# A change to a kernel

A Trainium2 kernel in Tile. Each change is traced through the code before it is run; then its result is given, and at the end why.

## The inputs

From the reference program:

~~~python
D_MODEL = 2048
BATCH = 1
SEQ = 256
DEPTH = 1
N_MEM = 256
LRU_WIDTH = D_MODEL
LRU_BLOCKS = 16
LRU_BLOCK_DIM = LRU_WIDTH // LRU_BLOCKS
CONV_WIDTH = 4
LRU_C = 8.0
HEAD_DIM = 128
N_Q_HEADS = 16
N_KV_HEADS = 4
Q_GROUP = N_Q_HEADS // N_KV_HEADS
WINDOW = 128
BLOCK = 128
N_X_HEADS = 4
X_HEAD_DIM = D_MODEL // N_X_HEADS
D_FF = 4 * D_MODEL
N_BRANCH = 3
ROPE_THETA = 10000.0
EPS = 1e-6
SPLITS = (LRU_WIDTH, LRU_WIDTH, N_Q_HEADS * HEAD_DIM, N_KV_HEADS * HEAD_DIM,
          N_KV_HEADS * HEAD_DIM, N_X_HEADS * X_HEAD_DIM, N_BRANCH * D_MODEL)
kernel_name = 'hybrid_rglru_swa_memxattn_block'
~~~

The reference program's inputs, by name, type and shape:

~~~text
x: float32 [1, 256, 2048]
mem: float32 [1, 256, 2048]
positions: int32 [1, 256]
norm_mix_pre: float32 [1, 2048]
norm_mix_post: float32 [1, 2048]
norm_mem: float32 [1, 2048]
w_in: float32 [1, 2048, 15360]
b_gate: float32 [1, 6144]
conv_w: float32 [1, 4, 2048]
conv_b: float32 [1, 2048]
wr_f: float32 [1, 16, 128, 128]
br_f: float32 [1, 16, 128]
wi_f: float32 [1, 16, 128, 128]
bi_f: float32 [1, 16, 128]
lam_f: float32 [1, 2048]
wr_b: float32 [1, 16, 128, 128]
br_b: float32 [1, 16, 128]
wi_b: float32 [1, 16, 128, 128]
bi_b: float32 [1, 16, 128]
lam_b: float32 [1, 2048]
attn_sink: float32 [1, 16]
w_mem_kv: float32 [1, 2048, 4096]
w_br_lru: float32 [1, 2048, 2048]
w_br_attn: float32 [1, 2048, 2048]
w_br_mem: float32 [1, 2048, 2048]
w_out: float32 [1, 2048, 2048]
norm_mlp_pre: float32 [1, 2048]
norm_mlp_post: float32 [1, 2048]
w_up: float32 [1, 2048, 8192]
w_down: float32 [1, 8192, 2048]
~~~

## The kernel

This version passes the check below. Parts that the changes do not touch are left out, as marked.

~~~python
from collections import deque
from contextlib import ExitStack
import concourse.bass as bass
import concourse.tile as tile
from concourse import mybir
from concourse.masks import make_identity
F32 = mybir.dt.float32
F32R = mybir.dt.float32r
BF16 = mybir.dt.bfloat16
I32 = mybir.dt.int32
AF = mybir.ActivationFunctionType
ALU = mybir.AluOpType
AX = mybir.AxisListType
P = 128
S = 256
D = 2048
KT = D // P
HALF = KT * P // 2
NFF = 4
NCH = 344
NPAGE = 29
EPS = 1e-6
MAGIC = 12582912.0
INV_2PI_NUM = 15915494309189533576888376337251436203445964574046
INV_2PI_DEN = 10 ** 50
TWO_PI = 6.2831850051879883
VEC = {}
def _vec_layout():
    at = 0
    for name, n in (
        ("norm_mix_pre", 16), ("norm_mix_post", 16), ("norm_mem", 16), ("norm_mlp_pre", 16),
        ("norm_mlp_post", 16), ("b_gate", 48), ("conv_w", 64), ("conv_b", 16), ("br_f", 16),
        ("bi_f", 16), ("br_b", 16), ("bi_b", 16), ("lam_f", 16), ("lam_b", 16),
    ):
        VEC[name] = at
        at += n
    return at
NVEC = _vec_layout()
def _pieces(bits, count):
    from fractions import Fraction
    rest = Fraction(INV_2PI_NUM, INV_2PI_DEN)
    out = []
    for _ in range(count):
        e = 0
        while abs(rest) * Fraction(2) ** e < 1:
            e += 1
        scale = Fraction(2) ** (e + bits - 1)
        c = Fraction(round(rest * scale)) / scale
        out.append(float(c))
        rest -= c
    return out
class Body:
    def __init__(self, tc, ctx, io):
        self.tc, self.nc, self.io = tc, tc.nc, io
        ec = ctx.enter_context
        self.const = ec(tc.tile_pool(name="const", bufs=1))
        self.wraw = ec(tc.tile_pool(name="wraw", bufs=5))
        self.wsp = ec(tc.tile_pool(name="wsp", bufs=4))
        self.pages = ec(tc.tile_pool(name="pages", bufs=NPAGE))
        self.tmp = ec(tc.tile_pool(name="tmp", bufs=6))
        self.small = ec(tc.tile_pool(name="small", bufs=6))
        self.pmm = ec(tc.tile_pool(name="pmm", bufs=4, space=bass.MemoryType.PSUM))
        self.psc = ec(tc.tile_pool(name="psc", bufs=2, space=bass.MemoryType.PSUM))
        self.ptp = ec(tc.tile_pool(name="ptp", bufs=1, space=bass.MemoryType.PSUM))
        self.pav = ec(tc.tile_pool(name="pav", bufs=1, space=bass.MemoryType.PSUM))
        self.plan = []
        self.held = {}
        self.bg = deque()
    def page_fp(self, name):
        return self.pages.tile([P, 4, S], F32, tag="pg", name=name)
    def page_act(self, name):
        return self.pages.tile([P, 2, 2 * S], F32R, tag="pg", name=name)
    def act(self, name):
        return [None] * 8, name
    def t1(self, name="t1", bufs=None):
        return self.tmp.tile([P, S], F32, tag="t1", name=name)
    def pump(self, n=1):
        for _ in range(n):
            if self.bg:
                self.bg.popleft()()
    def flush(self):
        while self.bg:
            self.bg.popleft()()
    def part(self, src, hi, lo):
        nc = self.nc
        raw = self.wraw.tile([P, HALF], F32, tag="raw", name="raw")
        nc.sync.dma_start(raw, src)
        nc.scalar.activation(hi, raw, AF.Copy)
        nc.vector.tensor_tensor(lo, raw, hi.bitcast(F32), op=ALU.subtract)
    def emit(self, c, h):
        if c >= NCH or (c, h) in self.held:
            return
        wh = self.wsp.tile([P, HALF], F32R, tag="wh", name="wh")
        wl = self.wsp.tile([P, HALF], F32R, tag="wl", name="wl")
        self.part(self.io["wall"][c][:, h * HALF:(h + 1) * HALF], wh, wl)
        self.held[c, h] = (wh, wl)
    def ahead(self):
        for h in range(2):
            self.emit(len(self.plan), h)
    def chunk(self, spec):
        c = len(self.plan)
        self.plan.append(spec)
        for h in range(2):
            self.emit(c, h)
        return [self.held.pop((c, h)) for h in range(2)]
    def mm(self, ps, w, act, k):
        nc = self.nc
        wh, wl = (x[:, (k % 8) * P:(k % 8 + 1) * P] for x in w[k // 8])
        a = act[k // 2][:, k % 2, :]
        if k == KT - 1:
            nc.tensor.matmul(ps[:, S:], wl, a[:, :S], start=False, stop=False)
            nc.tensor.matmul(ps, wh, a, start=False, stop=True)
        else:
            nc.tensor.matmul(ps, wh, a, start=(k == 0), stop=False)
            nc.tensor.matmul(ps[:, S:], wl, a[:, :S], start=False, stop=False)
    def proj(self, act, spec):
        w = self.chunk(spec)
        ps = self.pmm.tile([P, 2 * S], F32, tag="mm", name="ps")
        for k in range(KT):
            self.mm(ps, w, act, k)
        self.ahead()
        return ps
    def proj2(self, act, specs):
        c = len(self.plan)
        for h in range(2):
            for i in range(2):
                self.emit(c + i, h)
        w = [self.chunk(s) for s in specs]
        ps = [self.pmm.tile([P, 2 * S], F32, tag="mm", name="ps") for _ in range(2)]
        for k in range(KT):
            for i in range(2):
                self.mm(ps[i], w[i], act, k)
        self.ahead()
        return ps
    def proj_one(self, act, spec):
        nc = self.nc
        w = self.chunk(spec)
        ps = self.pmm.tile([P, 2 * S], F32, tag="mm", name="ps")
        o = ps[:, :S]
        for k in range(KT):
            wh, wl = (x[:, (k % 8) * P:(k % 8 + 1) * P] for x in w[k // 8])
            a = act[k // 2][:, k % 2, :]
            nc.tensor.matmul(o, wh, a[:, :S], start=(k == 0), stop=False)
            nc.tensor.matmul(o, wh, a[:, S:], start=False, stop=False)
            nc.tensor.matmul(o, wl, a[:, :S], start=False, stop=(k == KT - 1))
        self.ahead()
        return o
    def proj_tok(self, act, specs, pump=2):
        nc = self.nc
        pst = [self.pmm.tile([P, 512], F32, tag="mm", name="pst") for _ in range(2)]
        for ci, spec in enumerate(specs):
            w = self.chunk(spec)
            for kk in range(4):
                k = ci * 4 + kk
                wh, wl = (x[:, (kk % 2) * 512:(kk % 2 + 1) * 512] for x in w[kk // 2])
                a = act[k // 2][:, k % 2, :]
                for t in range(2):
                    xh = a[:, t * P:(t + 1) * P]
                    xl = a[:, S + t * P:S + (t + 1) * P]
                    nc.tensor.matmul(pst[t], xh, wh, start=(k == 0), stop=False)
                    nc.tensor.matmul(pst[t], xh, wl, start=False, stop=False)
                    nc.tensor.matmul(pst[t], xl, wh, start=False, stop=(k == KT - 1))
            self.ahead()
            self.pump(pump)
        return pst
    def ysum(self, ps, out, r=None):
        t = self.t1("evac")
        self.nc.scalar.activation(t, ps[:, S:2 * S], AF.Copy)
        self.nc.vector.tensor_tensor(out, ps[:, :S], t, op=ALU.add)
        if r is not None:
            self.nc.gpsimd.tensor_tensor(out, out, r, op=ALU.mult)
    def split(self, src, hi, lo):
        self.nc.scalar.activation(hi, src, AF.Copy)
        self.nc.vector.tensor_tensor(lo, src, hi.bitcast(F32), op=ALU.subtract)
    def hl(self, act, t):
        a = act[t // 2]
        return a[:, t % 2, :S], a[:, t % 2, S:]
    def v(self, name, i):
        at = VEC[name] + i
        return self.vec[:, at:at + 1]
    def setup(self):
        nc, io = self.nc, self.io
        c = self.const
        self.vec = c.tile([P, NVEC], F32, name="vec")
        nc.sync.dma_start(self.vec, io["vec"])
        self.ones = c.tile([P, P], F32, name="ones")
        nc.gpsimd.memset(self.ones, 1.0)
        self.eps = c.tile([P, 1], F32, name="eps")
        nc.gpsimd.memset(self.eps, EPS)
        self.sink = c.tile([P, 16], F32, name="sink")
        self.nsink = c.tile([P, 16], F32, name="nsink")
        self.pos = c.tile([P, S], I32, name="pos")
        self.freq = c.tile([P, 1], F32, name="freq")
        self.cos2 = c.tile([P, 2, S], F32, name="cos2")
        self.sin2 = c.tile([P, 2, S], F32, name="sin2")
        self.rate = c.tile([P, 2, 32], F32, name="rate")
    def setup_rest(self):
        nc, io = self.nc, self.io
        c = self.const
        nc.sync.dma_start(self.sink, io["sink"])
        nc.sync.dma_start(self.pos, io["pos"])
        nc.sync.dma_start(self.freq, io["freq"])
        nc.vector.tensor_scalar(self.nsink, self.sink, -1.0, None, op0=ALU.mult)
        self.ident = c.tile([P, P], F32, name="ident")
        make_identity(nc, self.ident)
        self.identb = c.tile([P, P], BF16, name="identb")
        make_identity(nc, self.identb)
        self.masks = []
        for t in range(2):
            m = c.tile([P, P], BF16, name=f"mask{t}")
            nc.gpsimd.memset(m, 0.0)
            sgn = 1 if t == 0 else -1
            nc.gpsimd.affine_select(
                out=m, in_=m, compare_op=ALU.is_ge, fill=-1e30, base=0,
                pattern=[[-sgn, P]], channel_multiplier=sgn,
            )
            self.masks.append(m)
    def rates(self):
        nc = self.nc
        at = VEC["lam_f"]
        lam = self.vec[:, at:at + 32]
        def sm(name):
            return self.const.tile([P, 32], F32, name=name)
        nl, al, z, d, s, s2, p, q = (sm(f"rt_{i}") for i in range(8))
        nc.vector.tensor_scalar(nl, lam, -1.0, None, op0=ALU.mult)
        nc.vector.tensor_tensor(al, lam, nl, op=ALU.max)
        nc.scalar.activation(z, al, AF.Exp, scale=-1.0)
        nc.vector.tensor_scalar(d, z, 2.0, None, op0=ALU.add)
        nc.vector.reciprocal(d, d)
        nc.vector.tensor_tensor(s, z, d, op=ALU.mult)
        nc.vector.tensor_tensor(s2, s, s, op=ALU.mult)
        nc.vector.tensor_scalar(p, s2, 1.0 / 17, None, op0=ALU.mult)
        for k in range(7, 0, -1):
            nc.vector.scalar_tensor_tensor(p, p, 1.0 / (2 * k + 1), s2, op0=ALU.add, op1=ALU.mult)
        nc.vector.scalar_tensor_tensor(q, p, 1.0, s, op0=ALU.add, op1=ALU.mult)
        nc.vector.tensor_scalar(nl, nl, 0.0, None, op0=ALU.max)
        nc.vector.scalar_tensor_tensor(q, q, 2.0, nl, op0=ALU.mult, op1=ALU.add)
        nc.vector.tensor_scalar(self.rate[:, 0, :], q, 8.0, None, op0=ALU.mult)
        nc.vector.tensor_scalar(self.rate[:, 1, :], q, -8.0, None, op0=ALU.mult)
    def rotary(self):
        nc = self.nc
        V = nc.vector
        pg = self.page_fp("rot4")
        ang, lo, n, acc = (pg[:, i, :] for i in range(4))
        hi = self.page_act("roth")[:, 0, :S]
        V.tensor_copy(ang, self.pos)
        V.tensor_scalar(ang, ang, self.freq[:, 0:1], None, op0=ALU.mult)
        V.tensor_copy(hi, ang)
        V.tensor_tensor(lo, ang, hi.bitcast(F32), op=ALU.subtract)
        hif = hi.bitcast(F32)
        c = _pieces(12, 5)
        first = True
        for src, whole, direct in ((hif, c[:3], c[3:]), (lo, c[:2], c[2:4])):
            for x in whole:
                V.tensor_scalar(n, src, x, MAGIC, op0=ALU.mult, op1=ALU.add)
                V.tensor_scalar(n, n, -MAGIC, None, op0=ALU.add)
                if first:
                    V.scalar_tensor_tensor(acc, src, x, n, op0=ALU.mult, op1=ALU.subtract)
                    first = False
                else:
                    V.scalar_tensor_tensor(n, src, x, n, op0=ALU.mult, op1=ALU.subtract)
                    V.tensor_tensor(acc, acc, n, op=ALU.add)
            for x in direct:
                V.scalar_tensor_tensor(acc, src, x, acc, op0=ALU.mult, op1=ALU.add)
        for out, shift in ((self.sin2, 0.0), (self.cos2, 0.25)):
            if shift:
                V.tensor_scalar(acc, acc, shift, None, op0=ALU.add)
            V.tensor_scalar(n, acc, MAGIC, None, op0=ALU.add)
            V.tensor_scalar(n, n, -MAGIC, None, op0=ALU.add)
            V.tensor_tensor(acc, acc, n, op=ALU.subtract)
            nc.scalar.activation(n, acc, AF.Sin, scale=TWO_PI)
            for i in range(2):
                V.tensor_tensor(out[:, i, :], n, self.rx, op=ALU.mult)
    def rstd(self, ps_half, name, bufs=1):
        nc = self.nc
        r = self.tmp.tile([P, S], F32, tag=name, name=name, bufs=bufs)
        nc.scalar.activation(r, ps_half, AF.Sqrt, scale=1.0 / D, bias=self.eps[:, 0:1])
        nc.vector.reciprocal(r, r)
        return r
    def bsum(self, *accs):
        ps = self.psc.tile([P, 2 * S], F32, tag="sc", name="bs")
        for i, a in enumerate(accs):
            self.nc.tensor.matmul(ps[:, :S], self.ones, a, start=(i == 0), stop=(i == len(accs) - 1))
        return ps[:, :S]
    def pair_sq(self, eng, accs, key, y):
        if key not in accs:
            pg = self.page_fp("sq" + key)
            accs[key], accs[key, "t"] = pg[:, 0:2, :], pg[:, 2:4, :]
            eng.tensor_tensor(accs[key], y, y, op=ALU.mult)
        else:
            sq, t = accs[key], accs[key, "t"]
            eng.tensor_tensor(t, y, y, op=ALU.mult)
            eng.tensor_tensor(sq, sq, t, op=ALU.add)
    def square_into(self, acc, y, first):
        nc = self.nc
        if first:
            nc.gpsimd.tensor_tensor(acc, y, y, op=ALU.mult)
        else:
            t = self.t1("sqr")
            nc.gpsimd.tensor_tensor(t, y, y, op=ALU.mult)
            nc.gpsimd.tensor_tensor(acc, acc, t, op=ALU.add)
    def scaled_split(self, src, gcol, hi, lo):
        self.nc.scalar.activation(hi, src, AF.Identity, scale=gcol)
        self.nc.vector.scalar_tensor_tensor(lo, src, gcol, hi.bitcast(F32), op0=ALU.mult, op1=ALU.subtract)
    def by_token(self, r, name):
        nc = self.nc
        col = self.const.tile([P, 2], F32, name=name)
        for t in range(2):
            ps = self.psc.tile([P, 2 * S], F32, tag="sc", name="rt")
            nc.tensor.transpose(ps[:, :P], r[:, t * P:(t + 1) * P], self.ident)
            nc.vector.tensor_copy(col[:, t:t + 1], ps[:, 0:1])
        return col
    def first_act(self):
        nc = self.nc
        hm, accs = [], {}
        pages = [self.page_fp("xp") for _ in range(4)]
        for i in range(8):
            xp = pages[i // 2][:, 2 * (i % 2):2 * (i % 2) + 2, :]
            nc.sync.dma_start(xp, self.io["xT"][:, 2 * i:2 * i + 2, :])
            if i in (0, 1):
                self.emit(i, 0)
            hm.append(self.page_act("hm"))
            for j in range(2):
                self.scaled_split(xp[:, j, :], self.v("norm_mix_pre", 2 * i + j), *self.hl(hm, 2 * i + j))
        for c in range(2):
            self.emit(c, 1)
        for i in range(8):
            xp = pages[i // 2][:, 2 * (i % 2):2 * (i % 2) + 2, :]
            if i < 4:
                self.pair_sq(nc.gpsimd, accs, "p", xp)
            else:
                self.pair_sq(nc.vector, accs, "d", xp)
        self.accs = accs
        return hm
    def pair_rstd(self, accs, name):
        p, d = accs["p"], accs["d"]
        return self.rstd(self.bsum(p[:, 0, :], p[:, 1, :], d[:, 0, :], d[:, 1, :]), name)
    def mem_tasks(self, mn):
        nc = self.nc
        accs, box = {}, {}
        def load(g):
            def go():
                box[g] = self.page_fp("mp")
                nc.sync.dma_start(box[g], self.io["memT"][:, 4 * g:4 * g + 4, :])
                for i in range(2):
                    self.pair_sq(nc.gpsimd, accs, "p", box[g][:, 2 * i:2 * i + 2, :])
            return go
        def norm(k):
            def go():
                if k % 2 == 0:
                    mn.append(self.page_act("mn"))
                self.scaled_split(box[k // 4][:, k % 4, :], self.v("norm_mem", k), *self.hl(mn, k))
            return go
        def stat():
            p = accs["p"]
            self.rm = self.rstd(self.bsum(p[:, 0, :], p[:, 1, :]), "rm")
            self.rmcol = self.by_token(self.rm, "rmcol")
        out = []
        for g in range(4):
            out.append(load(g))
            out += [norm(4 * g + i) for i in range(4)]
        return out + [stat]
    def lru_group(self, g, hm, ylru, pump):
        nc = self.nc
        xrp = self.tmp.tile([P, 4, 260], F32, tag="xrp", name="xrp", bufs=1)
        nc.gpsimd.memset(xrp[:, :, 0:1], 0.0)
        nc.gpsimd.memset(xrp[:, :, S + 1:S + 3], 0.0)
        xc = self.page_fp("xc")
        xca = [self.page_act("xca") for _ in range(2)]
        gl = self.page_fp("gl")
        def conv(b):
            n = 4 * g + b
            o = xc[:, b, :]
            nc.vector.tensor_scalar(o, xrp[:, b, 0:S], self.v("conv_w", n), self.v("conv_b", n),
                                    op0=ALU.mult, op1=ALU.add)
            for j in range(1, 4):
                nc.vector.scalar_tensor_tensor(o, xrp[:, b, j:j + S], self.v("conv_w", 16 * j + n), o,
                                               op0=ALU.mult, op1=ALU.add)
            self.split(o, *self.hl(xca, b))
        b0 = 0
        if g == 0:
            pss = self.proj2(hm, [("F", "w_in", b * P) for b in range(2)])
            self.rx = self.pair_rstd(self.accs, "rx")
            for b in range(2):
                self.ysum(pss[b], xrp[:, b, 1:S + 1], self.rx)
                conv(b)
            self.startup()
            self.pump(pump)
            b0 = 2
        for b in range(b0, 4):
            ps = self.proj(hm, ("F", "w_in", (4 * g + b) * P))
            self.ysum(ps, xrp[:, b, 1:S + 1], self.rx)
            conv(b)
            self.pump(pump)
        for b in range(4):
            ps = self.proj(hm, ("F", "w_in", D + (4 * g + b) * P))
            self.ysum(ps, gl[:, b, :], self.rx)
            self.pump(pump)
        rp = [self.page_fp("rp") for _ in range(2)]
        ip = [self.page_fp("ip") for _ in range(2)]
        tt = nc.gpsimd.tensor_tensor
        box = {}
        def gate_weights(i):
            def go():
                pair = [self.pages.tile([P, HALF], F32R, tag="pg", name="gw") for _ in range(2)]
                self.part(self.io["wgate"][g][:, i * HALF:(i + 1) * HALF], *pair)
                box["w", i] = pair
            return go
        def gates(b, d):
            def go():
                n = 4 * g + b
                gh, gw = box["w", b // 2]
                xh, xl = self.hl(xca, b)
                ps = self.psc.tile([P, 2, S], F32, tag="sc", name="gps")
                for m in range(2):
                    at = (b % 2) * 512 + (2 * d + m) * P
                    wh, wl = gh[:, at:at + P], gw[:, at:at + P]
                    nc.tensor.matmul(ps[:, m, :], wh, xh, start=True, stop=False)
                    nc.tensor.matmul(ps[:, m, :], wh, xl, start=False, stop=False)
                    nc.tensor.matmul(ps[:, m, :], wl, xh, start=False, stop=True)
                sfx = "fb"[d]
                nc.scalar.activation(rp[d][:, b, :], ps[:, 0, :], AF.Sigmoid, bias=self.v("br_" + sfx, n))
                nc.scalar.activation(ip[d][:, b, :], ps[:, 1, :], AF.Sigmoid, bias=self.v("bi_" + sfx, n))
            return go
        def decay(d, b):
            def go():
                if b == 0:
                    box["T", d] = self.page_fp("T")
                    tt(ip[d], ip[d], xc, op=ALU.mult)
                T = box["T", d]
                at = 16 * d + 4 * g + b
                nc.scalar.activation(T[:, b, :], rp[d][:, b, :], AF.Tanh, scale=self.rate[:, 0, at:at + 1])
                nc.scalar.activation(rp[d][:, b, :], rp[d][:, b, :], AF.Exp, scale=self.rate[:, 1, at:at + 1])
            return go
        def beta(d):
            def go():
                a2 = self.page_fp("a2")
                tt(a2, rp[d], rp[d], op=ALU.mult)
                T = box["T", d]
                nc.vector.scalar_tensor_tensor(T, a2, 1.0, T, op0=ALU.add, op1=ALU.mult)
            return go
        def root(d):
            def go():
                T = box["T", d]
                nc.scalar.activation(T, T, AF.Sqrt)
                tt(ip[d], ip[d], T, op=ALU.mult)
            return go
        def gelu():
            nc.scalar.activation(gl, gl, AF.Gelu_apprx_tanh)
        def scan(d, b):
            def go():
                a, u, h = rp[d][:, b, :], ip[d][:, b, :], box["T", d][:, b, :]
                if d:
                    a, u, h = a[:, S - 1::-1], u[:, S - 1::-1], h[:, S - 1::-1]
                nc.vector.tensor_tensor_scan(h, a, u, 0.0, op0=ALU.mult, op1=ALU.add)
            return go
        def merge(b2):
            def go():
                s = slice(2 * b2, 2 * b2 + 2)
                tf, tb = box["T", 0], box["T", 1]
                tt(tf[:, s, :], tf[:, s, :], tb[:, s, :], op=ALU.add)
                nc.vector.tensor_tensor(gl[:, s, :], gl[:, s, :], tf[:, s, :], op=ALU.mult)
                pg = self.page_act("ylru")
                ylru.append(pg)
                self.split(gl[:, s, :], pg[:, :, :S], pg[:, :, S:])
            return go
        for i in range(2):
            self.bg.append(gate_weights(i))
            self.bg.extend(gates(b, d) for b in (2 * i, 2 * i + 1) for d in range(2))
        self.bg.extend(decay(d, b) for d in range(2) for b in range(4))
        self.bg.extend([beta(0), beta(1), root(0), root(1), gelu])
        for b in range(4):
            self.bg.extend([scan(0, b), scan(1, b)])
        self.bg.extend([merge(0), merge(1)])
    def rope_pair(self, act, specs):
        nc = self.nc
        ab = self.tmp.tile([P, 2, S], F32, tag="ab", name="ab", bufs=2)
        for i, spec in enumerate(specs):
            ps = self.proj(act, spec)
            self.ysum(ps, ab[:, i, :])
            self.pump(4)
        c2 = self.tmp.tile([P, 2, S], F32, tag="c2", name="c2", bufs=1)
        nc.gpsimd.tensor_tensor(c2, ab, self.cos2, op=ALU.mult)
        nc.gpsimd.tensor_tensor(ab, ab, self.sin2, op=ALU.mult)
        nc.gpsimd.tensor_tensor(c2[:, 0, :], c2[:, 0, :], ab[:, 1, :], op=ALU.subtract)
        nc.gpsimd.tensor_tensor(c2[:, 1, :], c2[:, 1, :], ab[:, 0, :], op=ALU.add)
        pg = self.page_act("rot")
        self.split(c2, pg[:, :, :S], pg[:, :, S:])
        return pg
    def softmax(self, ps, scale, head=None):
        nc = self.nc
        sm = self.small
        mx = sm.tile([P, 2], F32, tag="mx", name="mx")
        nc.vector.reduce_max(mx, ps, axis=AX.X)
        if head is None:
            nc.vector.tensor_scalar(mx, mx, -scale, None, op0=ALU.mult)
        else:
            nc.vector.tensor_scalar(mx, mx, -scale, self.nsink[:, head:head + 1], op0=ALU.mult, op1=ALU.min)
        pr = self.tmp.tile([P, 2, S], F32, tag="pr", name="pr", bufs=3)
        den = sm.tile([P, 2], F32, tag="den", name="den")
        for t in range(2):
            nc.scalar.activation(pr[:, t, :], ps[:, t, :], AF.Exp, bias=mx[:, t:t + 1], scale=scale,
                                 accum_out=den[:, t:t + 1])
        if head is not None:
            es = sm.tile([P, 2], F32, tag="es", name="es")
            nc.scalar.activation(es, mx, AF.Exp, bias=self.sink[:, head:head + 1], scale=1.0)
            nc.vector.tensor_tensor(den, den, es, op=ALU.add)
        nc.vector.reciprocal(den, den)
        for t in range(2):
            nc.vector.tensor_scalar(pr[:, t, :], pr[:, t, :], den[:, t:t + 1], None, op0=ALU.mult)
        return pr
    def p_transposed(self, pr):
        nc = self.nc
        tp = self.ptp.tile([P, 2, S], F32, tag="tp", name="tp")
# ... lines 515 to 517 left out
        pt = self.page_act("pt")
# ... lines 519 to 521 left out
    def attend(self, pt, vh, vl, at, hi, lo):
        nc = self.nc
        av = self.pav.tile([P, 2 * S], F32, tag="av", name="av")
        for kt in range(2):
            wh, wl = vh[:, kt, at:at + P], vl[:, kt, at:at + P]
            nc.tensor.matmul(av[:, :S], wh, pt[:, kt, :S], start=(kt == 0), stop=False)
            nc.tensor.matmul(av[:, :S], wh, pt[:, kt, S:], start=False, stop=False)
            nc.tensor.matmul(av[:, :S], wl, pt[:, kt, :S], start=False, stop=(kt == 1))
        nc.scalar.activation(hi, av[:, :S], AF.Copy)
        nc.vector.tensor_tensor(lo, av[:, :S], hi.bitcast(F32), op=ALU.subtract)
    def tok_split(self, pst, col, names):
        nc = self.nc
        vh = self.pages.tile([P, 2, 512], F32R, tag="pg", name=names[0])
        vl = self.pages.tile([P, 2, 512], F32R, tag="pg", name=names[1])
        for t in range(2):
            r = col[:, t:t + 1]
            nc.scalar.activation(vh[:, t, :], pst[t], AF.Identity, scale=r)
            nc.vector.scalar_tensor_tensor(vl[:, t, :], pst[t], r, vh[:, t, :].bitcast(F32),
                                           op0=ALU.mult, op1=ALU.subtract)
        return vh, vl
    def head_tasks(self, head, qa, sub, ka, vh, vl, yattn):
        nc = self.nc
        rows = slice(64 * sub, 64 * sub + 64)
        kv = head // 4
        box = {}
        def scores():
            ps = self.psc.tile([P, 2, S], F32, tag="sc", name="sc")
            for t in range(2):
                o = ps[:, t, :]
                far = ps[:, t, (1 - t) * P:(2 - t) * P]
                for part in range(2):
                    qh = qa[rows, part, t * P:(t + 1) * P]
                    ql = qa[rows, part, S + t * P:S + (t + 1) * P]
                    kh, kl = ka[rows, part, :S], ka[rows, part, S:]
                    nc.tensor.matmul(o, qh, kh, start=(part == 0), stop=False)
                    if part == 0:
                        nc.tensor.matmul(far, self.identb, self.masks[t], start=False, stop=False)
                    nc.tensor.matmul(o, qh, kl, start=False, stop=False)
                    nc.tensor.matmul(o, ql, kh, start=False, stop=(part == 1))
            box["ps"] = ps
        def soft():
            box["pr"] = self.softmax(box["ps"], 128.0 ** -0.5, head)
        def trans():
            box["pt"] = self.p_transposed(box["pr"])
        def av():
            if yattn[head // 2] is None:
                yattn[head // 2] = self.page_act("yattn")
            self.attend(box["pt"], vh, vl, (kv % 4) * P, *self.hl(yattn, head))
        return [scores, soft, trans, av]
    def mem_head(self, h, hm, mn, ymem):
        nc = self.nc
        qm = [self.page_act("qm") for _ in range(2)]
        for i in range(4):
            ps = self.proj(hm, ("F", "w_in", 7168 + (4 * h + i) * P))
            t = self.t1("y")
            self.ysum(ps, t, self.rx)
            self.split(t, *self.hl(qm, i))
            self.pump(2)
        mk = [self.page_act("mk") for _ in range(2)]
        for i in range(4):
            ps = self.proj(mn, ("F", "w_mem_kv", (4 * h + i) * P))
            t = self.t1("y")
            self.ysum(ps, t, self.rm)
            self.split(t, *self.hl(mk, i))
            self.pump(2)
        box = {}
        def scores():
            ps = self.psc.tile([P, 2, S], F32, tag="sc", name="msc")
            for t in range(2):
                o = ps[:, t, :]
                for i in range(4):
                    kh, kl = self.hl(mk, i)
                    qh, ql = self.hl(qm, i)
                    qh, ql = qh[:, t * P:(t + 1) * P], ql[:, t * P:(t + 1) * P]
                    nc.tensor.matmul(o, qh, kh, start=(i == 0), stop=False)
                    nc.tensor.matmul(o, qh, kl, start=False, stop=False)
                    nc.tensor.matmul(o, ql, kh, start=False, stop=(i == 3))
            box["ps"] = ps
        def soft():
            box["pr"] = self.softmax(box["ps"], 512.0 ** -0.5)
        def trans():
            box["pt"] = self.p_transposed(box["pr"])
        self.bg.extend([scores, soft, trans])
        pst = self.proj_tok(mn, [("T", "w_mem_kv", D + 512 * h, c) for c in range(4)])
        self.flush()
        mvh, mvl = self.tok_split(pst, self.rmcol, ("mvh", "mvl"))
        def av(i):
            def go():
                if i % 2 == 0:
                    ymem.append(self.page_act("ymem"))
                self.attend(box["pt"], mvh, mvl, i * P, *self.hl(ymem, 4 * h + i))
            return go
        self.bg.extend([av(i) for i in range(4)])
    def gate(self, j, n, hm):
        nc = self.nc
        ps = self.proj(hm, ("F", "w_in", 9216 + j * D + n * P))
        g = self.t1("gate")
        self.ysum(ps, g, self.rx)
        nc.scalar.activation(g, g, AF.Sigmoid, bias=self.v("b_gate", 16 * j + n))
        return g
    def branch(self, j, wname, n, y, g, out, prev):
        nc = self.nc
        ps = self.proj(y, ("F", wname, n * P))
        t = self.t1("br")
        self.ysum(ps, t)
        if prev is None:
            nc.gpsimd.tensor_tensor(out, t, g, op=ALU.mult)
        else:
            nc.gpsimd.tensor_tensor(t, t, g, op=ALU.mult)
            nc.gpsimd.tensor_tensor(out, t, prev, op=ALU.add)
    def startup(self):
        self.setup_rest()
        self.rates()
        self.bg.append(self.rotary)
    def run(self):
        nc = self.nc
        self.setup()
        hm = self.first_act()
        ylru, kact = [], []
        for g in range(4):
            self.lru_group(g, hm, ylru, 4)
            if g < 2:
                kact.append(self.rope_pair(hm, [("R", 6144, g, 0, 0), ("R", 6144, g, 0, 1)]))
            elif g == 2:
                self.rxcol = self.by_token(self.rx, "rxcol")
                pst = self.proj_tok(hm, [("T", "w_in", 6656, c) for c in range(4)], 4)
                vh, vl = self.tok_split(pst, self.rxcol, ("vh", "vl"))
        yattn = [None] * 8
        for gp in range(2):
            for j in range(4):
                qa = self.rope_pair(hm, [("Q", 4096, gp, j, 0), ("Q", 4096, gp, j, 1)])
                h0 = self.head_tasks(8 * gp + j, qa, 0, kact[gp], vh, vl, yattn)
                h1 = self.head_tasks(8 * gp + 4 + j, qa, 1, kact[gp], vh, vl, yattn)
                for a, b in zip(h0, h1):
                    self.bg.extend([a, b])
        merged = []
        for n in range(KT):
            if n % 4 == 0:
                merged.append(self.page_fp("merged"))
            g = self.gate(0, n, hm)
            self.pump(4)
            self.branch(0, "w_br_lru", n, ylru, g, merged[n // 4][:, n % 4, :], None)
            self.pump(4)
        self.flush()
        mn = []
        self.bg.extend(self.mem_tasks(mn))
        for n in range(KT):
            g = self.gate(1, n, hm)
# ... lines 670 to 687 left out
        acc = self.tmp.tile([P, S], F32, tag="sqacc", name="zacc", bufs=1)
# ... lines 689 to 708 left out
        accs = {}
        h2 = []
        for i in range(8):
            s = slice(2 * (i % 2), 2 * (i % 2) + 2)
            o, x = z[i // 2][:, s, :], x1[i // 2][:, s, :]
            for j in range(2):
                nc.gpsimd.tensor_tensor(o[:, j, :], o[:, j, :], r, op=ALU.mult)
            nc.vector.tensor_tensor(x, x, o, op=ALU.add)
            h2.append(self.page_act("h2"))
            for j in range(2):
                self.scaled_split(x[:, j, :], self.v("norm_mlp_pre", 2 * i + j), *self.hl(h2, 2 * i + j))
        ups = self.proj2(h2, [("F", "w_up", n * P) for n in range(2)])
        for i in range(8):
            s = slice(2 * (i % 2), 2 * (i % 2) + 2)
            x = x1[i // 2][:, s, :]
            if i < 4:
                self.pair_sq(nc.gpsimd, accs, "p", x)
            else:
                self.pair_sq(nc.vector, accs, "d", x)
        r2 = self.pair_rstd(accs, "r2")
        z2 = []
        acc = self.tmp.tile([P, S], F32, tag="sqacc", name="oacc", bufs=1)
        for q in range(NFF):
            u = []
            for n in range(KT):
                if q == 0 and n < 2:
                    ps = ups[n]
                else:
                    ps = self.proj(h2, ("F", "w_up", q * D + n * P))
                t = self.t1("y")
                self.ysum(ps, t, r2)
                nc.vector.scalar_tensor_tensor(t, t, 0.0, t, op0=ALU.max, op1=ALU.mult)
                if n % 2 == 0:
                    u.append(self.page_act("u"))
                self.split(t, *self.hl(u, n))
            for n in range(KT):
                if q == 0 and n % 4 == 0:
                    z2.append(self.page_fp("z2"))
# ... lines 747 to 773 left out
def _pack(plan, w):
    import numpy as np
    wall = np.empty((NCH, P, KT * P), np.float32)
    half = np.arange(64)
    def feature(m, cols):
        return m[:, cols].reshape(KT, P, P).transpose(1, 0, 2).reshape(P, KT * P)
    for c, spec in enumerate(plan):
        kind = spec[0]
        if kind == "F":
            m, at = w[spec[1]], spec[2]
            wall[c] = feature(m, slice(at, at + P))
        elif kind == "D":
            m, at = w["w_down"][spec[1] * D:(spec[1] + 1) * D], spec[2]
            wall[c] = feature(m, slice(at, at + P))
        elif kind == "R":
            base, gp, _, part = spec[1:]
            cols = [base + (2 * gp + s) * P + 64 * part + half for s in range(2)]
            wall[c] = feature(w["w_in"], np.concatenate(cols))
        elif kind == "Q":
            base, gp, j, part = spec[1:]
            cols = [base + (8 * gp + 4 * s + j) * P + 64 * part + half for s in range(2)]
            wall[c] = feature(w["w_in"], np.concatenate(cols))
        elif kind == "T":
            m, at, ci = w[spec[1]], spec[2], spec[3]
            wall[c] = m[ci * 512:(ci + 1) * 512, at:at + 512].reshape(4, P, 512).transpose(1, 0, 2).reshape(P, 2048)
    return wall
def kernel(**inputs):
    import numpy as np
    import concourse.bacc as bacc
    from concourse.bass_utils import run_bass_kernel_spmd
    a = {k: np.asarray(v) for k, v in inputs.items()}
    w = {k: a[k][0] for k in a if k not in ("x", "mem", "positions")}
    def cols(m):
        return m.reshape(-1, P).T
    arrays = {
# ... lines 809 to 813 left out
        "freq": np.tile(np.float32(10000.0) ** (-np.arange(64, dtype=np.float32) / np.float32(64)), 2)
# ... lines 815 to 817 left out
    io = {
        n: nc.dram_tensor(n, v.shape, mybir.dt.from_np(v.dtype), kind="ExternalInput").ap()
# ... lines 820 to 823 left out
    io["wgate"] = nc.dram_tensor("wgate", (4, P, KT * P), F32, kind="ExternalInput").ap()
    io["wall"] = nc.dram_tensor("wall", (NCH, P, KT * P), F32, kind="ExternalInput").ap()
    io["out"] = nc.dram_tensor("out", (P, KT, S), F32, kind="ExternalOutput").ap()
# ... lines 827 to 834 left out
~~~

## The check

Each version is built for the chip and then run in the instruction-level simulator with its race detector on. The run must end, and the outputs must be finite and agree with the reference within bounds. A version can fail by a data race, a semaphore race, a deadlock, NaN or inf, wrong values, a read of memory that it has not written, or a refusal by the build. The simulator fills memory that was never written with NaN and refuses most reads of bytes that still belong to an earlier tile. Tile gives a tile its slot at its first write; tiles of one tag take their slots in the order in which the code first writes them, while other ready work may be reordered; a deadlock over slots is found when the kernel is built.

## Change 1, to the kernel above

~~~diff
--- before.py
+++ after.py
@@ -120,17 +120,24 @@
             self.mm(ps, w, act, k)
         self.ahead()
         return ps
-    def proj2(self, act, specs):
-        c = len(self.plan)
-        for h in range(2):
-            for i in range(2):
-                self.emit(c + i, h)
-        w = [self.chunk(s) for s in specs]
-        ps = [self.pmm.tile([P, 2 * S], F32, tag="mm", name="ps") for _ in range(2)]
-        for k in range(KT):
-            for i in range(2):
-                self.mm(ps[i], w[i], act, k)
-        self.ahead()
+    def quad(self, act, specs):
+        nc = self.nc
+        ps = [self.pmm.tile([P, 2 * S], F32, tag="mm", name="ps") for _ in range(4)]
+        for ci, spec in enumerate(specs):
+            w = self.chunk(spec)
+            for kk in range(4):
+                k = 4 * ci + kk
+                a = act[k // 2][:, k % 2, :]
+                first, last = k == 0, k == KT - 1
+                for i in range(4):
+                    at = (kk % 2) * 512 + i * P
+                    wh, wl = (x[:, at:at + P] for x in w[kk // 2])
+                    if last:
+                        nc.tensor.matmul(ps[i][:, S:], wl, a[:, :S], start=False, stop=False)
+                    nc.tensor.matmul(ps[i], wh, a, start=first, stop=last)
+                    if not last:
+                        nc.tensor.matmul(ps[i][:, S:], wl, a[:, :S], start=False, stop=False)
+            self.ahead()
         return ps
     def proj_one(self, act, spec):
         nc = self.nc
@@ -191,8 +198,8 @@
         self.nsink = c.tile([P, 16], F32, name="nsink")
         self.pos = c.tile([P, S], I32, name="pos")
         self.freq = c.tile([P, 1], F32, name="freq")
-        self.cos2 = c.tile([P, 2, S], F32, name="cos2")
-        self.sin2 = c.tile([P, 2, S], F32, name="sin2")
+        self.cosr = c.tile([P, S], F32, name="cosr")
+        self.sinr = c.tile([P, S], F32, name="sinr")
         self.rate = c.tile([P, 2, 32], F32, name="rate")
     def setup_rest(self):
         nc, io = self.nc, self.io
@@ -237,40 +244,53 @@
         nc.vector.scalar_tensor_tensor(q, q, 2.0, nl, op0=ALU.mult, op1=ALU.add)
         nc.vector.tensor_scalar(self.rate[:, 0, :], q, 8.0, None, op0=ALU.mult)
         nc.vector.tensor_scalar(self.rate[:, 1, :], q, -8.0, None, op0=ALU.mult)
-    def rotary(self):
+    def rotary_tasks(self):
         nc = self.nc
         V = nc.vector
-        pg = self.page_fp("rot4")
-        ang, lo, n, acc = (pg[:, i, :] for i in range(4))
-        hi = self.page_act("roth")[:, 0, :S]
-        V.tensor_copy(ang, self.pos)
-        V.tensor_scalar(ang, ang, self.freq[:, 0:1], None, op0=ALU.mult)
-        V.tensor_copy(hi, ang)
-        V.tensor_tensor(lo, ang, hi.bitcast(F32), op=ALU.subtract)
-        hif = hi.bitcast(F32)
-        c = _pieces(12, 5)
-        first = True
-        for src, whole, direct in ((hif, c[:3], c[3:]), (lo, c[:2], c[2:4])):
-            for x in whole:
+        box = {}
+        def begin():
+            pg = self.page_fp("rot4")
+            box["v"] = [pg[:, i, :] for i in range(4)]
+            ang, lo, n, acc = box["v"]
+            hi = self.page_act("roth")[:, 0, :S]
+            box["hi"] = hi.bitcast(F32)
+            V.tensor_copy(ang, self.pos)
+            V.tensor_scalar(ang, ang, self.freq[:, 0:1], None, op0=ALU.mult)
+            V.tensor_copy(hi, ang)
+            V.tensor_tensor(lo, ang, hi.bitcast(F32), op=ALU.subtract)
+            V.memset(acc, 0.0)
+        def whole(name, x):
+            def go():
+                _, lo, n, acc = box["v"]
+                src = box["hi"] if name == "hi" else lo
                 V.tensor_scalar(n, src, x, MAGIC, op0=ALU.mult, op1=ALU.add)
                 V.tensor_scalar(n, n, -MAGIC, None, op0=ALU.add)
-                if first:
-                    V.scalar_tensor_tensor(acc, src, x, n, op0=ALU.mult, op1=ALU.subtract)
-                    first = False
-                else:
-                    V.scalar_tensor_tensor(n, src, x, n, op0=ALU.mult, op1=ALU.subtract)
-                    V.tensor_tensor(acc, acc, n, op=ALU.add)
-            for x in direct:
-                V.scalar_tensor_tensor(acc, src, x, acc, op0=ALU.mult, op1=ALU.add)
-        for out, shift in ((self.sin2, 0.0), (self.cos2, 0.25)):
-            if shift:
-                V.tensor_scalar(acc, acc, shift, None, op0=ALU.add)
-            V.tensor_scalar(n, acc, MAGIC, None, op0=ALU.add)
-            V.tensor_scalar(n, n, -MAGIC, None, op0=ALU.add)
-            V.tensor_tensor(acc, acc, n, op=ALU.subtract)
-            nc.scalar.activation(n, acc, AF.Sin, scale=TWO_PI)
-            for i in range(2):
-                V.tensor_tensor(out[:, i, :], n, self.rx, op=ALU.mult)
+                V.scalar_tensor_tensor(n, src, x, n, op0=ALU.mult, op1=ALU.subtract)
+                V.tensor_tensor(acc, acc, n, op=ALU.add)
+            return go
+        def direct(name, xs):
+            def go():
+                acc = box["v"][3]
+                src = box["hi"] if name == "hi" else box["v"][1]
+                for x in xs:
+                    V.scalar_tensor_tensor(acc, src, x, acc, op0=ALU.mult, op1=ALU.add)
+            return go
+        def wave(out, shift):
+            def go():
+                _, lo, n, acc = box["v"]
+                if shift:
+                    V.tensor_scalar(acc, acc, shift, None, op0=ALU.add)
+                V.tensor_scalar(n, acc, MAGIC, None, op0=ALU.add)
+                V.tensor_scalar(n, n, -MAGIC, None, op0=ALU.add)
+                V.tensor_tensor(acc, acc, n, op=ALU.subtract)
+                nc.scalar.activation(out, acc, AF.Sin, scale=TWO_PI)
+                nc.gpsimd.tensor_tensor(out, out, self.rx, op=ALU.mult)
+                if not shift:
+                    nc.gpsimd.tensor_scalar(out[:64], out[:64], -1.0, None, op0=ALU.mult)
+            return go
+        c = _pieces(12, 5)
+        return ([begin] + [whole("hi", x) for x in c[:3]] + [whole("lo", x) for x in c[:2]]
+                + [direct("hi", c[3:]), direct("lo", c[2:4]), wave(self.sinr, 0.0), wave(self.cosr, 0.25)])
     def rstd(self, ps_half, name, bufs=1):
         nc = self.nc
         r = self.tmp.tile([P, S], F32, tag=name, name=name, bufs=bufs)
@@ -317,24 +337,17 @@
         for i in range(8):
             xp = pages[i // 2][:, 2 * (i % 2):2 * (i % 2) + 2, :]
             nc.sync.dma_start(xp, self.io["xT"][:, 2 * i:2 * i + 2, :])
-            if i in (0, 1):
-                self.emit(i, 0)
             hm.append(self.page_act("hm"))
+            if i < 2:
+                self.emit(0, i)
             for j in range(2):
                 self.scaled_split(xp[:, j, :], self.v("norm_mix_pre", 2 * i + j), *self.hl(hm, 2 * i + j))
-        for c in range(2):
-            self.emit(c, 1)
         for i in range(8):
-            xp = pages[i // 2][:, 2 * (i % 2):2 * (i % 2) + 2, :]
-            if i < 4:
-                self.pair_sq(nc.gpsimd, accs, "p", xp)
-            else:
-                self.pair_sq(nc.vector, accs, "d", xp)
+            self.pair_sq(nc.gpsimd, accs, "p", pages[i // 2][:, 2 * (i % 2):2 * (i % 2) + 2, :])
         self.accs = accs
         return hm
     def pair_rstd(self, accs, name):
-        p, d = accs["p"], accs["d"]
-        return self.rstd(self.bsum(p[:, 0, :], p[:, 1, :], d[:, 0, :], d[:, 1, :]), name)
+        return self.rstd(self.bsum(*(accs[k][:, i, :] for k in "pd" if k in accs for i in range(2))), name)
     def mem_tasks(self, mn):
         nc = self.nc
         accs, box = {}, {}
@@ -352,8 +365,7 @@
                 self.scaled_split(box[k // 4][:, k % 4, :], self.v("norm_mem", k), *self.hl(mn, k))
             return go
         def stat():
-            p = accs["p"]
-            self.rm = self.rstd(self.bsum(p[:, 0, :], p[:, 1, :]), "rm")
+            self.rm = self.pair_rstd(accs, "rm")
             self.rmcol = self.by_token(self.rm, "rmcol")
         out = []
         for g in range(4):
@@ -377,21 +389,19 @@
                 nc.vector.scalar_tensor_tensor(o, xrp[:, b, j:j + S], self.v("conv_w", 16 * j + n), o,
                                                op0=ALU.mult, op1=ALU.add)
             self.split(o, *self.hl(xca, b))
-        b0 = 0
         if g == 0:
-            pss = self.proj2(hm, [("F", "w_in", b * P) for b in range(2)])
+            pss = self.quad(hm, [("T", "w_in", 0, c) for c in range(4)])
             self.rx = self.pair_rstd(self.accs, "rx")
-            for b in range(2):
+            self.startup()
+            for b in range(4):
                 self.ysum(pss[b], xrp[:, b, 1:S + 1], self.rx)
                 conv(b)
-            self.startup()
-            self.pump(pump)
-            b0 = 2
-        for b in range(b0, 4):
-            ps = self.proj(hm, ("F", "w_in", (4 * g + b) * P))
-            self.ysum(ps, xrp[:, b, 1:S + 1], self.rx)
-            conv(b)
-            self.pump(pump)
+        else:
+            for b in range(4):
+                ps = self.proj(hm, ("F", "w_in", (4 * g + b) * P))
+                self.ysum(ps, xrp[:, b, 1:S + 1], self.rx)
+                conv(b)
+                self.pump(pump)
         for b in range(4):
             ps = self.proj(hm, ("F", "w_in", D + (4 * g + b) * P))
             self.ysum(ps, gl[:, b, :], self.rx)
@@ -472,21 +482,18 @@
         for b in range(4):
             self.bg.extend([scan(0, b), scan(1, b)])
         self.bg.extend([merge(0), merge(1)])
-    def rope_pair(self, act, specs):
-        nc = self.nc
-        ab = self.tmp.tile([P, 2, S], F32, tag="ab", name="ab", bufs=2)
-        for i, spec in enumerate(specs):
-            ps = self.proj(act, spec)
-            self.ysum(ps, ab[:, i, :])
-            self.pump(4)
-        c2 = self.tmp.tile([P, 2, S], F32, tag="c2", name="c2", bufs=1)
-        nc.gpsimd.tensor_tensor(c2, ab, self.cos2, op=ALU.mult)
-        nc.gpsimd.tensor_tensor(ab, ab, self.sin2, op=ALU.mult)
-        nc.gpsimd.tensor_tensor(c2[:, 0, :], c2[:, 0, :], ab[:, 1, :], op=ALU.subtract)
-        nc.gpsimd.tensor_tensor(c2[:, 1, :], c2[:, 1, :], ab[:, 0, :], op=ALU.add)
-        pg = self.page_act("rot")
-        self.split(c2, pg[:, :, :S], pg[:, :, S:])
-        return pg
+    def rope(self, act, spec, hi, lo):
+        nc = self.nc
+        ps = self.proj(act, spec)
+        y = self.t1("ry")
+        self.ysum(ps, y)
+        w = self.tmp.tile([P, S], F32, tag="swap", name="swap", bufs=3)
+        nc.gpsimd.dma_start(w[:64], y[64:])
+        nc.gpsimd.dma_start(w[64:], y[:64])
+        nc.gpsimd.tensor_tensor(y, y, self.cosr, op=ALU.mult)
+        nc.gpsimd.tensor_tensor(w, w, self.sinr, op=ALU.mult)
+        nc.gpsimd.tensor_tensor(y, y, w, op=ALU.add)
+        self.split(y, hi, lo)
     def softmax(self, ps, scale, head=None):
         nc = self.nc
         sm = self.small
@@ -539,25 +546,21 @@
             nc.vector.scalar_tensor_tensor(vl[:, t, :], pst[t], r, vh[:, t, :].bitcast(F32),
                                            op0=ALU.mult, op1=ALU.subtract)
         return vh, vl
-    def head_tasks(self, head, qa, sub, ka, vh, vl, yattn):
-        nc = self.nc
-        rows = slice(64 * sub, 64 * sub + 64)
+    def head_tasks(self, head, qa, ka, vh, vl, yattn):
+        nc = self.nc
         kv = head // 4
         box = {}
         def scores():
             ps = self.psc.tile([P, 2, S], F32, tag="sc", name="sc")
+            kh, kl = self.hl(ka, kv)
             for t in range(2):
                 o = ps[:, t, :]
                 far = ps[:, t, (1 - t) * P:(2 - t) * P]
-                for part in range(2):
-                    qh = qa[rows, part, t * P:(t + 1) * P]
-                    ql = qa[rows, part, S + t * P:S + (t + 1) * P]
-                    kh, kl = ka[rows, part, :S], ka[rows, part, S:]
-                    nc.tensor.matmul(o, qh, kh, start=(part == 0), stop=False)
-                    if part == 0:
-                        nc.tensor.matmul(far, self.identb, self.masks[t], start=False, stop=False)
-                    nc.tensor.matmul(o, qh, kl, start=False, stop=False)
-                    nc.tensor.matmul(o, ql, kh, start=False, stop=(part == 1))
+                qh, ql = (x[:, t * P:(t + 1) * P] for x in qa)
+                nc.tensor.matmul(o, qh, kh, start=True, stop=False)
+                nc.tensor.matmul(far, self.identb, self.masks[t], start=False, stop=False)
+                nc.tensor.matmul(o, qh, kl, start=False, stop=False)
+                nc.tensor.matmul(o, ql, kh, start=False, stop=True)
             box["ps"] = ps
         def soft():
             box["pr"] = self.softmax(box["ps"], 128.0 ** -0.5, head)
@@ -566,7 +569,7 @@
         def av():
             if yattn[head // 2] is None:
                 yattn[head // 2] = self.page_act("yattn")
-            self.attend(box["pt"], vh, vl, (kv % 4) * P, *self.hl(yattn, head))
+            self.attend(box["pt"], vh, vl, kv * P, *self.hl(yattn, head))
         return [scores, soft, trans, av]
     def mem_head(self, h, hm, mn, ymem):
         nc = self.nc
@@ -631,8 +634,8 @@
             nc.gpsimd.tensor_tensor(out, t, prev, op=ALU.add)
     def startup(self):
         self.setup_rest()
-        self.rates()
-        self.bg.append(self.rotary)
+        self.bg.append(self.rates)
+        self.bg.extend(self.rotary_tasks())
     def run(self):
         nc = self.nc
         self.setup()
@@ -640,20 +643,26 @@
         ylru, kact = [], []
         for g in range(4):
             self.lru_group(g, hm, ylru, 4)
-            if g < 2:
-                kact.append(self.rope_pair(hm, [("R", 6144, g, 0, 0), ("R", 6144, g, 0, 1)]))
-            elif g == 2:
+            if 0 < g < 3:
+                kact.append(self.page_act("kact"))
+                for i in (2 * g - 2, 2 * g - 1):
+                    self.rope(hm, ("F", "w_in", 6144 + i * P), *self.hl(kact, i))
+                    self.pump(4)
+            elif g == 3:
                 self.rxcol = self.by_token(self.rx, "rxcol")
                 pst = self.proj_tok(hm, [("T", "w_in", 6656, c) for c in range(4)], 4)
                 vh, vl = self.tok_split(pst, self.rxcol, ("vh", "vl"))
         yattn = [None] * 8
-        for gp in range(2):
-            for j in range(4):
-                qa = self.rope_pair(hm, [("Q", 4096, gp, j, 0), ("Q", 4096, gp, j, 1)])
-                h0 = self.head_tasks(8 * gp + j, qa, 0, kact[gp], vh, vl, yattn)
-                h1 = self.head_tasks(8 * gp + 4 + j, qa, 1, kact[gp], vh, vl, yattn)
-                for a, b in zip(h0, h1):
-                    self.bg.extend([a, b])
+        for i in range(8):
+            qa = self.page_act("qa")
+            pair = []
+            for j in range(2):
+                a = qa[:, j, :S], qa[:, j, S:]
+                self.rope(hm, ("F", "w_in", 4096 + (2 * i + j) * P), *a)
+                pair.append(self.head_tasks(2 * i + j, a, kact, vh, vl, yattn))
+                self.pump(4)
+            for a, b in zip(*pair):
+                self.bg.extend([a, b])
         merged = []
         for n in range(KT):
             if n % 4 == 0:
@@ -717,7 +726,7 @@
             h2.append(self.page_act("h2"))
             for j in range(2):
                 self.scaled_split(x[:, j, :], self.v("norm_mlp_pre", 2 * i + j), *self.hl(h2, 2 * i + j))
-        ups = self.proj2(h2, [("F", "w_up", n * P) for n in range(2)])
+        ups = self.quad(h2, [("T", "w_up", 0, c) for c in range(4)])
         for i in range(8):
             s = slice(2 * (i % 2), 2 * (i % 2) + 2)
             x = x1[i // 2][:, s, :]
@@ -731,7 +740,7 @@
         for q in range(NFF):
             u = []
             for n in range(KT):
-                if q == 0 and n < 2:
+                if q == 0 and n < 4:
                     ps = ups[n]
                 else:
                     ps = self.proj(h2, ("F", "w_up", q * D + n * P))
@@ -785,14 +794,6 @@
         elif kind == "D":
             m, at = w["w_down"][spec[1] * D:(spec[1] + 1) * D], spec[2]
             wall[c] = feature(m, slice(at, at + P))
-        elif kind == "R":
-            base, gp, _, part = spec[1:]
-            cols = [base + (2 * gp + s) * P + 64 * part + half for s in range(2)]
-            wall[c] = feature(w["w_in"], np.concatenate(cols))
-        elif kind == "Q":
-            base, gp, j, part = spec[1:]
-            cols = [base + (8 * gp + 4 * s + j) * P + 64 * part + half for s in range(2)]
-            wall[c] = feature(w["w_in"], np.concatenate(cols))
         elif kind == "T":
             m, at, ci = w[spec[1]], spec[2], spec[3]
             wall[c] = m[ci * 512:(ci + 1) * 512, at:at + 512].reshape(4, P, 512).transpose(1, 0, 2).reshape(P, 2048)
~~~

### Trace

1. Hunks in the diff's order.
 - `proj2` becomes `quad`: four `pmm` tiles, four "T" chunks.
 - Const tiles `cosr`, `sinr` `[P, S]` replace `cos2`, `sin2` `[P, 2, S]`.
 - `rotary` becomes ten background tasks over pages `rot4`, `roth`.
 - `first_act` emits chunk 0 only; all squares go to GpSimd.
 - `pair_rstd` takes whichever keys exist; `stat` uses it.
 - `lru_group(0)` uses `quad` and loses a pump.
 - `rope` replaces `rope_pair`: tags "ab" and "c2" go, "swap" with 3 slots comes, plus two GpSimd DMAs.
 - `head_tasks` uses 128-row operands.
 - `startup` queues `rates`; `run` moves K to g=1,2 and V to g=3, and Q becomes one head per projection.
 - `w_up` uses `quad`; `_pack` drops "R" and "Q".

2. `quad` indexing. "T" packing puts row `512*ci + 128*kk + p` and column c at offset `kk*512 + c`. A half is 1024 wide, so kk=0,1 are half 0 and kk=2,3 half 1. `w[kk // 2]` with `at = (kk % 2) * 512 + i * P` matches. At ci=0, kk=0, i=0: offset 0, k=0. At ci=1, kk=3, i=2: half 1, offset 768, k=7. At ci=3, kk=3, i=3: half 1, offset 896, k=15. Each is `[128,128]` against `[128,512]`.

3. `quad` accumulation. Does a start clear another group? Each `ps[i]` is 2 KiB, one whole bank, so four banks. By the Trainium skill a first matmul clears bits only in its own bank and written quadrants. At k=0 the full-width `wh` matmul starts; at k=15 `wl` goes first and the full `wh` carries `stop=last`.

4. Slots around `quad`. `pmm` has exactly four. In group 0, `pair_rstd` uses `psc`, `startup` queues work, and the four `ysum` calls drain all banks before the next `proj`. No pump sits between. For `w_up`, `r2` uses `psc`; n=0..3 read `ups[n]` before n=4 projects. Weights: one chunk is two halves and `ahead` adds two, four slots each for "wh" and "wl".

5. Chunk count against 344. Group 0's first four: previously 2+2, now 4. K 4 and 4; V 4 and 4; Q 16 and 16; `w_up` q=0: 2+14 then, 4+12 now. The total holds. `emit(0, 0)` and `emit(0, 1)` are what `chunk` pops first.

6. Space. Const shrinks by 2 KiB; "ab" and "c2" took 4+2 KiB, "swap" takes 3. Growth is negative.

7. Rotary tasks. `V.memset(acc, 0.0)` precedes the first `acc` add. The sum runs hi 3, lo 2 whole pieces, then direct `c[3:]` and `c[2:4]`: the same terms in another order. `wave(self.sinr, 0.0)` reduces, takes Sin, multiplies by `rx`, negates rows 0..63; the cosine adds 0.25 to the reduced `acc`. `self.rx` is set before `startup`. Are tables written before the first read? After `startup` the queue holds 1+10=11 tasks; four `gl` projections pump 16. `rope` first runs at g=1, and `decay`, reading `rate`, comes later than `rates`.

8. `rope` arithmetic. Columns of a head are halves 0..63 and 64..127. `w[:64]` gets `y[64:]` and `w[64:]` gets `y[:64]`. Row 5: y5·cos − y69·sin; row 69: y69·cos + y5·sin. `freq` is tiled twice, so both halves share angles. This agrees with the old pair formula, with `rx` inside the tables.

9. `rope` hazards. Could the `y` multiply by `cosr` overtake the two DMAs reading `y`? Both are accesses to a pool tile, and Tile derives the write-after-read wait and the wait on both DMA completions before `w` is read. SBUF-to-SBUF from GpSimd needs no cast. The removed blocks held no manual waits.

10. Scores. `qa` slices are `[128,128]`, `self.hl(ka, kv)` gives page `kv // 2`. Heads 0, 7, 15 give kv 0, 1, 3. The t=0 group ends before t=1 starts in the same bank, so a cleared bit costs nothing. Mask matmul follows the start. `kv * P` reaches 384 of 512. `yattn` page `head // 2` is i for heads 2i, 2i+1, and `a` is bound by argument.

11. Page pressure, groups. A group queues 33 tasks. Group 1 pumps 32, so one merge remains, run during K; FIFO keeps `ylru` order. Group 2's K leaves hm 8, ylru 4, kact 2, group-2 pages xc 1, xca 1 (after the first release), gl 1, rp/ip 4, gate weights 2: 23. Group 3's first conv adds two: 25. At V, 20+6=26 at most. Q i=0: hm 8, ylru 6, kact 2, v 2, gl 1, rp/ip 4, T 2, qa 1, a2 1: 27.

12. Page pressure, Q tail. Backlog settles at 17. At i=7 the first write of `qa`: hm 8 + ylru 8 + kact 1 + v 2 = 19, qa of 5, 6, 7, yattn 5, one pt: 28 of 29. Then both pts and two qa give 28; `attend`'s matmuls finish with the first pt before the ScalarE write to the new yattn page, so it frees its slot.

13. At n=0 of `merged`: 19, qa7, yattn 6, merged 1 make 27; first pt 28, second pt 29 in code order. Is it a cycle? The first pt's readers in `attend` write only `pav`, so it frees. Then yattn page 6 can take that slot, while the second `attend` waits on the single `pav` slot. What else frees a page? Scores of i=7 read `qa` 7 and `kact`, and write only `psc`, whose slots are freed by the i=6 softmaxes. They need no page, so they are ready work that may run ahead; they release qa7 and the second kact page. The cycle does not close. Later, n=12 holds 8+8+8+4=28.

14. `pair_rstd`: `for k in "pd" if k in accs` gives two terms with "p" only; all eight pairs are in "p" in `first_act`. In the MLP both keys exist. `p_transposed`, and parts of `run` and `kernel`, are partly left out; nothing printed there uses a removed name.

15. Weighing. No certain fault was found: indices, chunk order, signs and first writes agree. The riskiest new access is the yattn page 6 write at n=0 under 29 page slots, closed by the first pt, whose readers in `attend` write only `pav`; the scores' `psc`-only output, `ps = self.psc.tile([P, 2, S], F32, tag="sc", name="sc")`, lets qa7 and kact go as well. If something does fail, a slot deadlock would come first. The forecast is a pass.

Verdict before the run: it passes the check (chance of passing: 80 in 100).

### Result

The version passed the check.

## Why change 1 passed

A near version read memory that it had not written, or went out of bounds:

~~~text
RuntimeError: Attempt to read data for sbuf tensor cosr_95 (id: 13) accessed memory that's uninitialized
~~~

From that version to this one:

~~~diff
--- before.py
+++ after.py
@@ -636,4 +636,5 @@
         self.setup_rest()
         self.bg.append(self.rates)
+        self.bg.extend(self.rotary_tasks())
     def run(self):
         nc = self.nc
@@ -643,12 +644,10 @@
         for g in range(4):
             self.lru_group(g, hm, ylru, 4)
-            if g == 0:
-                self.bg.extend(self.rotary_tasks())
-            elif g < 3:
+            if 0 < g < 3:
                 kact.append(self.page_act("kact"))
                 for i in (2 * g - 2, 2 * g - 1):
                     self.rope(hm, ("F", "w_in", 6144 + i * P), *self.hl(kact, i))
                     self.pump(4)
-            else:
+            elif g == 3:
                 self.rxcol = self.by_token(self.rx, "rxcol")
                 pst = self.proj_tok(hm, [("T", "w_in", 6656, c) for c in range(4)], 4)
~~~

Background tasks run only when `pump` or `flush` pops them, first in first out, and Tile orders a read only after writes that the code issued earlier. The weakest place is `cosr`/`sinr`, written by the last two tasks of `rotary_tasks` and read by `rope` from g=1.

The line that keeps it right is `self.bg.extend(self.rotary_tasks())` in `startup`. The queue then holds 1 + 10 = 11 tasks, and the four `gl` projections of group 0 pop up to 4 × 4 = 16, before `lru_group` queues its own 33.

In the near version the extend followed `lru_group(0)`, so the ten tasks stood behind 33. Group 1 pops 8 × 4 = 32, which leaves one merge and all ten rotary tasks. The first `rope` reads `self.cosr` before any pump of its own, so no writer had been issued. The message names `cosr`, the first table that `rope` reads, and the two versions differ only in where the tasks are queued. The deciding rule comes from the code (FIFO queue, issue order); the message confirms it. On a chip that read would take stale bytes (not run).

The trace in hindsight. The forecast was right. Step 7 decided it: 11 tasks against 16 pops, tables complete before g=1; the near run confirms that this was the live risk. One item of step 1 is false: `lru_group(0)` loses three `pump` calls, the one after `startup` and those after b=2 and b=3, not one; step 7 is not affected, since it counts only the four `gl` projections. The counts recompute: 33 tasks per group, 32 pops, backlog 17, 28 pages at i=7, 27 at n=0 before the two pts, 28 at n=12. Step 15 put the riskiest access at the yattn page; that page pressure is real, but the fault actually met nearby was the table read closed in step 7. Its ranking of a slot deadlock as first to fail was a guess. Step 13 leaned on ready work being reordered; the pass settles that the build found no slot cycle. Step 14 alone touched left-out lines.

To carry over. When a setup routine becomes several tasks on a FIFO background queue, count the tasks ahead of the last writer and the pops issued before the first reader. Queue position, not the mere presence of the writer, decides whether the table is written first.
